# A change to a kernel

A Trainium2 kernel in raw Bass. Each change is traced through the code before it is run; then its result is given, and at the end why.

## The inputs

From the reference program:

~~~python
D_MODEL = 2048
BATCH = 1
SEQ = 256
DEPTH = 1
MEM_LEN = 256
A_HEADS = 6
A_HEAD_DIM = 128
A_KV_RANK = 256
IDX_HEADS = 16
IDX_DIM = 64
TOPK_MAX = 256
Q_BLOCK = 128
B_HEADS = 12
B_KV_HEADS = 2
B_HEAD_DIM = 64
WINDOW = 128
BAND_BLOCK = 128
C_HEADS = 4
C_HEAD_DIM = 128
NUM_BUCKETS = 32
MAX_DISTANCE = 128
EPS = 1e-6
A_WIDTH = A_HEADS * A_HEAD_DIM
B_WIDTH = B_HEADS * B_HEAD_DIM
B_KV_WIDTH = B_KV_HEADS * B_HEAD_DIM
C_WIDTH = C_HEADS * C_HEAD_DIM
N_BRANCH = 3
IN_SIZES = (A_WIDTH, A_KV_RANK, IDX_HEADS * IDX_DIM, IDX_DIM, IDX_HEADS, A_WIDTH,
            B_WIDTH, B_KV_WIDTH, B_KV_WIDTH, B_WIDTH,
            C_WIDTH, C_WIDTH,
            N_BRANCH * D_MODEL)
IN_COLS = sum(IN_SIZES)
N_META = 16
POOL_WIDTH = D_MODEL // 2
POOL_WINDOWS = (2, 4, 8, 16)
N_POOL_GROUPS = len(POOL_WINDOWS)
POOL_GROUP_DIM = POOL_WIDTH // N_POOL_GROUPS
CONV_WIDTH = D_MODEL // 2
CONV_KERNEL = 31
D_FF = 4 * D_MODEL
IN_COLS_2 = POOL_WIDTH + 2 * CONV_WIDTH + 2 * D_MODEL
def setup_inputs(seed=0):
    out = dict(first_inputs(seed))
    for name, value in second_inputs(seed + 1).items():
        if name != "x":
            out[name + "_2"] = value
    return out
def setup_inputs(seed=0):
    import zlib
    import numpy as np
    out = dict(_drawn_inputs(seed))
    spreads = {}
    factors = {'norm_g': 2.907,
     'kv_norm_g': 8.0,
     'idx_k_ln_g': 4.277,
     'idx_k_ln_b': 7.786,
     'q_norm_a': 8.0,
     'k_norm_a': 8.0,
     'q_norm_b': 8.0,
     'k_norm_b': 8.0,
     'sinks_b': 200.0,
     'mem_norm_g': 8.0,
     'q_norm_c': 8.0,
     'k_norm_c': 8.0,
     'gate_bias': 8.0,
     'b_dw_2': 200.0,
     'conv_ln_b_2': 200.0,
     'meta_2': 6.211,
     'g_pre_mix_2': 8.0,
     'pool_scale_2': 8.0,
     'conv_ln_g_2': 64.0,
     'g_post_mix_2': 8.0,
     'g_pre_mlp_2': 8.0,
     'g_post_mlp_2': 8.0}
    for name, (base, spread) in spreads.items():
        noise = np.random.default_rng([zlib.crc32(name.encode()), seed]).standard_normal(out[name].shape)
        drawn = base * np.exp(spread * noise) if base else spread * noise
        out[name] = __import__('jax').numpy.asarray(drawn.astype(out[name].dtype))
    for name, factor in factors.items():
        out[name] = (out[name] * factor).astype(out[name].dtype)
    return out
~~~

## The kernel

This version passes the check below. Parts that the changes do not touch are left out, as marked.

~~~python
import math
from contextlib import ExitStack
import numpy as np
import concourse.bass as bass
from concourse import mybir
F32 = mybir.dt.float32
F32R = mybir.dt.float32r
ALU = mybir.AluOpType
ACT = mybir.ActivationFunctionType
AX = mybir.AxisListType.X
P = 128
D = 2048
KT = D // P
T = 256
META = 16
TM = T + META
# ... lines 17 to 32 left out
STAGES = 8
COPIES = 16
PAIRS = 4
# ... lines 36 to 50 left out
N0 = sum(n for _, n in ROWS0)
# ... lines 52 to 62 left out
    return [int(np.argmax(b == k)) for k in range(BUCKETS)] + [T]
class Chain:
    def __init__(self, eng, sem):
        self.eng, self.sem, self.n, self.term = eng, sem, 0, 0
    def __call__(self, ins):
        ins.then_inc(self.sem, 1)
        self.n += 1
        self.eng.wait_ge(self.sem, self.n + self.term)
    def put(self, ins):
        ins.then_inc(self.sem, 1)
        self.n += 1
def repeat(eng, count, unroll, body, chain=None, links=0):
    whole = count // unroll
    start = 0
    if whole >= 2:
        n0 = chain.n if chain else 0
        with eng.Fori(0, whole) as i:
            if chain:
                chain.term = i * links
            for u in range(unroll):
                body(i, u)
        if chain:
            assert chain.n - n0 == links, (chain.n - n0, links)
            chain.n, chain.term = n0 + whole * links, 0
        start = whole * unroll
# ... lines 88 to 95 stand in the diff
        self.ready, self.rows, self.by_rows = ready, rows, cols == ROW
class Job:
    def __init__(self, steps, parts, unroll, by_tile=0, in_turns=0, sevens=()):
        self.steps, self.parts, self.unroll, self.by_tile, self.sevens = steps, parts, unroll, by_tile, sevens
        self.pieces = [(p, pn, sum(p.slabs[:q]), kt, q == len(p.slabs) - 1) for pn, p in enumerate(parts) for q, kt in enumerate(p.slabs)]
        if in_turns:
            self.pieces.sort(key=lambda piece: (piece[2], piece[1]) if piece[2] < in_turns else (in_turns + piece[1], piece[2]))
        self.kinds = [None] * len(self.pieces)
        if sevens:
            whole = {(pn, k // 2): (p, pn, k, kt, last) for p, pn, k, kt, last in self.pieces}
            listed = []
            for pairs in SEVEN_ORDER:
                if pairs[0] in sevens:
                    (a, b), pair = (whole[pn, pairs[0]] for pn in range(2)), pairs[0]
                    listed += [(a, LEFT), (b, RIGHT), (a, OUTER), (a, INNER)]
                else:
                    listed += [(whole[pn, pair], None) for pn in range(2) for pair in pairs]
            self.pieces, self.kinds = [piece for piece, _ in listed], [kind for _, kind in listed]
        self.ends = {piece[1]: idx for idx, piece in enumerate(self.pieces)}
        self.S = len(self.pieces)
    def place(self, slab0, group0):
        self.slab0, self.group0 = slab0, group0
        return slab0 + self.steps * self.S, group0 + self.steps * len(self.parts)
    def slab(self, i, u, idx):
        n = self.slab0 + u * self.S + idx
        return n + i * (self.unroll * self.S), n
    def group(self, i, u, part):
        g = self.group0 + u * len(self.parts) + part
        last = self.slab0 + u * self.S + self.ends[part]
        return g + i * (self.unroll * len(self.parts)), g % 2, last + i * (self.unroll * self.S)
def build(nc, A, out):
    ctx = ExitStack()
    with ctx:
        ctx.enter_context(nc.sbuf_tensor("arena", [P, 53200], F32))
        BASE = 16512
        def at(name, kb, shape, dt=F32):
# ... lines 132 to 135 left out
        w_high = at("w_high", 32, [P, PAIRS, SLAB, GROUP], F32R)
        w_low = at("w_low", 48, [P, PAIRS, SLAB, GROUP], F32R)
        stage_rows = at("stage_rows", 0, [P, STAGES, 2, ROW])
        high_rows = at("high_rows", 32, [P, PAIRS, 2, ROW], F32R)
        low_rows = at("low_rows", 48, [P, PAIRS, 2, ROW], F32R)
# ... lines 141 to 148 left out
        tmp = at("tmp", 76.5, [P, 2, 2 * TM])
# ... lines 150 to 217 left out
        f_sums = at("f_sums", Z + 32, [P, len(SEVENS), 2, 4, P], F32R)
        f_raw = at("f_raw", 72.25, [P, 4, P])
        z_at = ((Z + 44, Z + 46, Z + 80, Z + 82), (Z + 116, Z + 118, Z + 120, 80.75))
        z_rows = [[at(f"z_rows{step}{b}", kb, [P, ROW]) for b, kb in enumerate(places)] for step, places in enumerate(z_at)]
# ... lines 222 to 242 left out
        issued, high_done, split_done, used, acc_free = sem("issued"), sem("high_done"), sem("split_done"), sem("used"), sem("acc_free")
        act_link, dve_link, pool_link = sem("act_link"), sem("dve_link"), sem("pool_link")
        S = {}
        def s(name):
            if name not in S:
                S[name] = sem(name)
            return S[name]
        starts = bucket_starts()
        A = {n: (v[0] if v.shape[0] == 1 else v) for n, v in A.items()}
# ... lines 252 to 263 left out
        INDEX_AT = {"early": {21: 0, 22: 2, 25: 4, 26: 6, 29: 8, 30: 10}, "late": {0: 12, 1: 14}}
# ... lines 265 to 270 left out
        def unit_table(stage):
            return {name: {at[stage]: UNITS[first + i] for i, at in enumerate(places)} for name, (first, places) in PLACES.items()}
# ... lines 273 to 284 left out
        def rs_col(kind, i=0):
            return rs[:, RS[kind] + i:RS[kind] + i + 1]
        def stages(table, n, lag):
            return table.get(n - lag)
# ... lines 289 to 312 left out
        class Tokens:
            def __init__(self, pair, first):
                self.pair, self.first = pair, first
            def __getitem__(self, at):
                _, k, half, cols = at
                return self.pair[:, k, half, self.first + cols.start:self.first + cols.stop]
# ... lines 319 to 331 left out
        for w, b, slabs, before in (("w_up_a", 0, 3, 0), ("w_up_c", 2, 2, 3), ("w_up_b", 1, 3, 5)):
# ... lines 333 to 343 left out
                                 by_rows(A["w_pool_out_2"], 0, [2] * 4, y_pair, ("y_pair_ready", 0))], 4)),
            ("conv_out", Job(4, [by_rows(A["w_conv_out_2"], 0, [2] * 4, conv_pair, ("conv_ready", 0))], 4)),
            ("w_o_2", Job(4, [by_rows(A["w_o_2"], 0, [2] * 8, m_pair, ("m_ready", 0))], 2, LAST)),
        ]
        for q in range(4):
            def up_part(group):
                return Part(A["w_up_2"], q * D + group * GROUP, full, rhs_of(u2), ("pair_ready", 24))
            if q == 0:
                order.append(("w_up_first", Job(1, [by_rows(A["w_up_2"], 0, [2] * 8, u2, ("pair_ready", 24))], 1)))
            order.append((f"w_up{q}", Job(6, [up_part(2)], 2) if q == 0 else Job(8, [up_part(0)], 2)))
            if q < 3:
                order.append((f"w_down{q}", Job(2, [Part(A["w_down_2"], half * ROW, [2] * 8, None, ("f_ready", 8 * q), cols=ROW, stride=2 * ROW, row0=q * KT, rows=f_pair)
                                                    for half in range(2)], 2, sevens=SEVENS)))
            else:
                order.append((f"w_down{q}", Job(4, [Part(A["w_down_2"], 0, [2] * 8, None, ("f_ready", 8 * q), cols=ROW, stride=ROW, row0=q * KT, rows=f_pair)], 2, LAST)))
        slab0 = group0 = 0
        for name, job in order:
            slab0, group0 = job.place(slab0, group0)
            jobs[name], job.name = job, name
        names = [name for name, _ in order]
        stream_of_slabs = [(job, step, idx) for _, job in order for step in range(job.steps) for idx in range(job.S)]
        SPREAD_AT = (5, 8, 11, 14, 17, 20, 23, 26)
        SUMS_BEFORE = {}
        for name, job in order:
            for step in range(job.steps):
# ... lines 369 to 375 stand in the diff
        def load_slab(sp, job, i, u, idx):
            step = i * job.unroll + u
            n, n_static = job.slab(i, u, idx)
            p, _, k, kt, _ = job.pieces[idx]
            slot = n_static % STAGES
            if job.kinds[idx] in (OUTER, INNER):
                return
            sp.wait_ge(split_done, n + 1)
            sp.sem_inc(issued, 1)
            rows = slice((p.row0 + k) * P, (p.row0 + k + kt) * P)
            src = p.w[rows, bass.ds(p.col0 + step * p.stride, p.cols)] if p.stride else p.w[POOL_ORDER[step], :, :]
            sp.dma_start((stage_rows if p.by_rows else stage)[:, slot, 0:kt, 0:p.cols], src.rearrange("(k p) n -> p k n", p=P)).then_inc(landed[slot], 16)
        def round_high(act, job, i, u, idx):
            n, n_static = job.slab(i, u, idx)
            p, _, k, kt, _ = job.pieces[idx]
            slot, pr = n_static % STAGES, n_static % PAIRS
            act.wait_ge(landed[slot], 16 * (n_static // STAGES + 1) + i * (16 * (job.unroll * job.S // STAGES)))
            if job is jobs["w_up_first"] and idx < 3:
                act.activation(first_high[:, idx], stage_rows[:, slot], ACT.Copy).then_inc(high_done, 1)
                return
            act.wait_ge(used, n + 1)
            src, high = (stage_rows, high_rows) if p.by_rows else (stage, w_high)
            k_from = 1 if job.kinds[idx] == RIGHT else 0
            act.activation(high[:, pr, k_from:kt, 0:p.cols], src[:, slot, k_from:kt, 0:p.cols], ACT.Copy).then_inc(high_done, 1)
        def subtract_low(dve, job, i, u, idx):
            n, n_static = job.slab(i, u, idx)
            p, _, k, kt, _ = job.pieces[idx]
            slot, pr = n_static % STAGES, n_static % PAIRS
            if isinstance(n, int) and n in SUMS_BEFORE:
                weight_sums(dve, *SUMS_BEFORE[n])
            dve.wait_ge(high_done, n + 1)
            if job is jobs["w_up_first"] and idx < 3:
                dve.tensor_tensor(first_low[:, idx], stage_rows[:, slot], first_high[:, idx].bitcast(F32), ALU.subtract).then_inc(split_done, 1)
                return
            src, high, low = (stage_rows, high_rows, low_rows) if p.by_rows else (stage, w_high, w_low)
            k_from = 1 if job.kinds[idx] == RIGHT else 0
            dve.tensor_tensor(low[:, pr, k_from:kt, 0:p.cols], src[:, slot, k_from:kt, 0:p.cols],
                              high[:, pr, k_from:kt, 0:p.cols].bitcast(F32), ALU.subtract).then_inc(split_done, 1)
        def weight_sums(dve, kind, n):
            left, right, outer, inner = (2 * ((n + e) % STAGES) for e in range(4))
            if kind == OUTER:
                slab_landed(dve, n)
                slab_landed(dve, n + 1)
                dve.wait_ge(split_done, n + 2 + 1)
                ends = stage_tiles[:, left:left + 4:3, :] if left < right else stage_tiles[:, right + 1:left + 1:left - right - 1, :]
                dve.tensor_tensor(stage_tiles[:, outer:outer + 2, :], ends,
                                  stage_tiles[:, right:right + 1, :].to_broadcast([P, 2, ROW]), ALU.add).then_inc(landed[(n + 2) % STAGES], 16)
            elif kind == "first_inner":
                slab_landed(dve, n + 2)
                dve.wait_ge(split_done, n + 3 + 1)
                dve.tensor_tensor(stage_tiles[:, inner, :], stage_tiles[:, outer if left < right else outer + 1, :], stage_tiles[:, right + 1, :], ALU.add).then_inc(s("inner_sum"), 1)
            else:
                dve.wait_ge(s("inner_sum"), 1 + sevens_before(n))
                dve.tensor_tensor(stage_tiles[:, inner + 1, :], stage_tiles[:, inner, :], stage_tiles[:, left + 1, :], ALU.add).then_inc(landed[(n + 3) % STAGES], 16)
        def sevens_before(n):
            return sum(1 for at, (kind, _) in SUMS_BEFORE.items() if kind == INNER and at < n)
        def stream(eng, split, name, body=None, chain=None, links=0, beside=None, lead=None, hold=0, at_once=False):
            job = jobs[name]
            tail = -(-PAIRS // job.S)
            def step(i, u, known):
                for idx, (_, part, _, _, last) in enumerate(job.pieces):
                    ahead = u * job.S + idx + PAIRS
                    at = (i * job.unroll + u) * job.S + idx if lead or hold else 0
                    if lead:
                        lead(at)
                    if at_once and last and body:
                        body(i, u, part)
                    if hold and at >= job.steps * job.S - hold:
                        pass
                    elif known:
                        n = job.slab0 + i * job.unroll * job.S + ahead
                        if n < len(stream_of_slabs):
                            j2, s2, idx2 = stream_of_slabs[n]
                            split(eng, j2, s2 // j2.unroll, s2 % j2.unroll, idx2)
                    else:
                        split(eng, job, i, ahead // job.S, ahead % job.S)
                    if last and body and not at_once:
                        body(i, u, part)
                    if beside:
                        beside((i * job.unroll + u) * job.S + idx)
            count = job.steps - tail
            looped = 0 if beside or count // job.unroll < 2 else count // job.unroll * job.unroll
            if looped:
                repeat(eng, looped, job.unroll, lambda i, u: step(i, u, False), chain, links * job.unroll)
            for n in range(looped, job.steps):
                step(n // job.unroll, n % job.unroll, True)
        def by_tile(pe, job, i, u, between):
            pieces = list(enumerate(job.pieces))[-job.by_tile:]
            for t in range(2):
                for idx, (p, part, k0, kt, _) in pieces:
                    n, n_static = job.slab(i, u, idx)
                    pr = n_static % PAIRS
                    _, bank, _ = job.group(i, u, part)
# ... lines 469 to 474 left out
                    for k in range(kt):
                        final = k0 + k == sum(p.slabs) - 1
# ... lines 477 to 481 left out
                    if t == 1:
                        mm.then_inc(used, 1)
# ... lines 484 to 487 left out
        def first_by_tile(pe, job, between):
            g, bank, _ = job.group(0, 0, 0)
            pe.wait_ge(acc_free, g + 1)
            for t in range(2):
                for idx in range(4):
                    n, n_static = job.slab(0, 0, idx)
                    p, _, k0, kt, _ = job.pieces[idx]
# ... lines 495 to 500 left out
                    high_src, low_src = (first_high[:, idx], first_low[:, idx]) if idx < 3 else (high_rows[:, n_static % PAIRS], low_rows[:, n_static % PAIRS])
# ... lines 502 to 506 left out
                    if t == 1:
                        mm.then_inc(used, 1)
                    between(t, idx)
        def multiply(pe, job, i, u, beside=None, between=None, first_slab=None):
            for idx, (p, part, k0, kt, last) in enumerate(job.pieces):
                if job.by_tile and i * job.unroll + u == job.steps - 1 and idx >= job.S - job.by_tile:
                    if idx == job.S - job.by_tile:
# ... lines 514 to 520 left out
                if job.kinds[idx]:
                    seven_products(pe, job, i, u, idx, n)
                    if beside:
                        beside((i * job.unroll + u) * job.S + idx)
                    continue
                g, bank, _ = job.group(i, u, part)
                if k0 == 0:
                    pe.wait_ge(acc_free, g + 1)
                pr = n_static % PAIRS
# ... lines 530 to 535 left out
                for k in range(kt if p.rows else 0):
                    if by_k:
                        by_k(idx, k)
                    first, final = k0 + k == 0, last and k == kt - 1
                    high, low = (v[:, pr, k, 0:p.cols] for v in ((high_rows, low_rows) if p.by_rows else (w_high, w_low)))
                    for t in range(2):
                        bk = acc[:, 2 * bank + t, 0:p.cols]
                        x_high, x_low = (p.rows[:, k0 + k, half, t * P:(t + 1) * P] for half in range(2))
                        pe.matmul(bk, x_high, high, start=first, stop=False)
                        pe.matmul(bk, x_high, low, start=False, stop=False)
                        mm = pe.matmul(bk, x_low, high, start=False, stop=final)
                for j in range(0 if p.rows else p.cols // P):
# ... lines 548 to 550 left out
                    if p.width:
                        for k in range(kt):
                            first, final = k0 + k == 0, last and k == kt - 1
                            a, b = p.rhs(k0 + k if p.stride else 2 * POOL_ORDER[u] + k)
                            dst = bk[:, 0:p.width]
                            pe.matmul(dst, tile(w_high, k), b, start=first, stop=False)
# ... lines 557 to 566 left out
                mm.then_inc(used, 1)
                if beside:
                    beside((i * job.unroll + u) * job.S + idx)
        def seven_products(pe, job, i, u, idx, n):
            p, _, k0, _, _ = job.pieces[idx]
            kind, pr, pair = job.kinds[idx], n % PAIRS, k0 // 2
            turned = 1 if (n - 2) % STAGES == STAGES - 1 else 0
            e, step = SEVENS.index(pair), int(job.name[-1]) * job.steps + i * job.unroll + u
            (_, one, _), (_, two, _) = (job.group(i, u, part) for part in range(2))
            if kind == LEFT:
                pe.wait_ge(s("f_sums_ready"), len(SEVENS) * int(job.name[-1]) + e + 1)
                if e == 0 and step:
                    if step <= 2:
                        pe.wait_ge(s("z_copied"), 4 * step)
                    else:
                        pe.wait_ge(s("z_summed"), 4 * (step - 2))
# ... lines 583 to 586 left out
            products = {LEFT: [(0, x1, aux[:, 0, :], True), (1, x2, acc[:, 2 * one, :], False)],
                        RIGHT: [(1, sums[3], acc[:, 2 * two, :], False)],
                        OUTER: [(turned, sums[1], aux[:, 1, :], True), (1 - turned, sums[0], aux[:, 3, :], True)],
                        INNER: [(0, sums[2], aux[:, 2, :], True), (1, x4, acc[:, 2 * one + 1, :], False)]}[kind]
            for k, (x_high, x_low), bk, own in products:
# ... lines 592 to 594 left out
                mm = pe.matmul(bk, x_low, high, start=False, stop=own and e == len(SEVENS) - 1)
            mm.then_inc(used, 1)
        def group_done(eng, job, i, u, part=0):
            g, bank, last = job.group(i, u, part)
            eng.wait_ge(used, PAIRS + last + 1)
# ... lines 600 to 606 left out
        def _(sp):
# ... lines 608 to 612 left out
            for name in names:
                job = jobs[name]
                if name == "mem_kv":
                    xr = x_of_rows
                    for n in range(job.S):
# ... lines 618 to 627 left out
                        for c, lo, hi in MEM_AFTER.get(n, ()):
# ... lines 629 to 638 left out
                if job.sevens:
                    for step in range(job.steps):
                        for idx in range(job.S):
                            load_slab(sp, job, step // job.unroll, step % job.unroll, idx)
                    continue
                repeat(sp, job.steps, job.unroll, lambda i, u: [load_slab(sp, job, i, u, idx) for idx in range(job.S)])
# ... lines 645 to 650 left out
        def _(pool):
# ... lines 652 to 670 left out
            for r in range(P // COPIES):
                first = r * COPIES
                pool.wait_ge(used, PAIRS + jobs["early"].slab0 + READ_AT + 2 * r)
                pool.dma_start(toep[first:first + COPIES, :, :],
                               bass.AP(bias_dram, P - 1 - first, [[3 * P - 1, COPIES], [3 * P * COPIES, NB], [1, T]])).then_inc(s("toep_in"), 16)
# ... lines 676 to 688 left out
            def gated(first, src, gates, tiles):
                for r in range(tiles // 2):
                    q = first + r
# ... lines 692 to 737 left out
            pool.wait_ge(used, PAIRS + jobs["conv_out"].slab0)
            pool.dma_start(mix_gain[:], A["g_post_mix_2"].partition_broadcast(P)).then_inc(s("gains_in"), 16)
            pool.wait_ge(s("gains_in"), 16)
            pool.wait_ge(used, PAIRS + jobs["w_up3"].slab0)
# ... lines 742 to 749 left out
        def _(act):
            def rounding(name, body=None, beside=None, at_once=False):
                stream(act, round_high, name, body, beside=beside, at_once=at_once)
# ... lines 753 to 762 left out
            def high_unit(pair, gain, q, first):
# ... lines 764 to 794 left out
            def mem_evacuate(step, dst):
                banks, group = group_done(act, jobs["mem_kv"], 0, 0, step)
# ... lines 797 to 799 left out
                act.wait_ge(s("mem_rows"), 2 * step + 2)
# ... lines 801 to 860 left out
            def index_steps(name, n):
                first = stages(INDEX_AT[name], n, 0)
                for h in () if first is None else (first, first + 1):
# ... lines 864 to 867 left out
            def head_steps(name, n):
# ... lines 869 to 881 left out
                for h in stages(LOGITS_AT[name], n, 1) or ():
                    kind, c = HEADS[h]
                    l, _ = logits_of(h)
# ... lines 885 to 944 left out
            def beside_late(name):
                def steps(n):
# ... lines 947 to 955 left out
                    p = SCALE_AT.get(n - 3)
# ... lines 957 to 968 left out
                    r = SILU_AT.get(n)
# ... lines 970 to 979 left out
            def silu(name, first, steps, gates, rounds, n):
                r = {0: 0, 1: 1, 4: 2}.get(n, rounds)
                if r < rounds:
                    if r == 0:
                        act.wait_ge(s("gate_used"), steps)
                    silu_step(first + r, gates, r)
            def gate_groups(name, n0, split_before, beside):
                def body(i, u, part):
# ... lines 988 to 995 left out
                    for t in range(2):
                        act.wait_ge(s("gate_in"), 2 * n + t + 1)
                        act.activation(gate[:, t, 0:ROW], tmp[:, t, 0:ROW], ACT.Sigmoid).then_inc(s("sig_ready"), 1)
# ... lines 999 to 1008 left out
            def merged_high(name, n):
                r = MERGED_AT[name].get(n)
# ... lines 1011 to 1030 left out
            def residual_squares(n):
                r = SQUARES_AT.get(n)
# ... lines 1033 to 1041 left out
            def residual_high(name, n):
                r = RESIDUAL_AT[name].get(n)
# ... lines 1044 to 1062 left out
            def d_high(name, n):
                q = D_AT[name].get(n)
# ... lines 1065 to 1068 left out
                act.activation(d_pair[:, 2 * g:2 * g + 2, 0, :], tmp[:, q % 2, 0:2 * T].rearrange("p (a t) -> p a t", a=2), ACT.Copy).then_inc(s("d_high"), 1)
            rounding("glu_in", glu_body, beside_values)
            rounding("pools", beside=lambda n: d_high("pools", n))
            def layer_norm_steps(n):
# ... lines 1073 to 1078 left out
                q = LN_ACT.get(n - 1)
                if q is not None:
                    conv_high(q)
                q = LN_ACT.get(n)
# ... lines 1083 to 1121 left out
            def mix_high(name, n):
                r = MIXED_AT[name].get(n)
# ... lines 1124 to 1126 left out
            rounding("conv_gates", gate_b_body, lambda n: d_high("conv_gates", n), at_once=True)
# ... lines 1128 to 1134 left out
            def mixed_body(i, u, part):
# ... lines 1136 to 1138 left out
                banks, _ = group_done(act, jobs["w_o_2"], i, u)
# ... lines 1140 to 1146 left out
            def last_mixed(n):
# ... lines 1148 to 1151 left out
                t = {28: 0, 31: 1}.get(n)
# ... lines 1153 to 1160 left out
                _, bank, _ = jobs["w_o_2"].group(1, 1, 0)
# ... lines 1162 to 1187 left out
            def beside_up0(n):
                if n == 0:
                    for q in range(2):
                        high_turned(f_pair, q, q, "f_turned", "f_high")
                square_residual(n)
# ... lines 1193 to 1204 left out
            def copy_z(q):
                job = jobs[f"w_down{q}"]
                inner = max(idx for idx, kind in enumerate(job.kinds) if kind == INNER)
                def beside(n):
                    step, idx = n // job.S, n % job.S
                    for b in {inner: (0, 1), inner + 2: (2, 3)}.get(idx, ()):
                        act.wait_ge(used, PAIRS + job.slab0 + step * job.S + inner + 1)
                        act.activation(z_rows[step][b][:], aux[:, b, :], ACT.Copy).then_inc(s("z_copied"), 1)
                return beside
            for q in range(4):
                rounding(f"w_up{q}", beside=beside_up0 if q == 0 else None)
                rounding(f"w_down{q}", last_down if q == 3 else None, beside=copy_z(q) if q == 0 else None)
        @block.tensor
        def _(pe):
            def products(name, beside=None, between=None, first=None):
                job = jobs[name]
                if beside:
                    for step in range(job.steps):
                        multiply(pe, job, step // job.unroll, step % job.unroll, beside, between, None if step else first)
                    return
                repeat(pe, job.steps, job.unroll, lambda i, u: multiply(pe, job, i, u))
            def keep_running(count, bank):
                for _ in range(count):
                    pe.transpose(aux[:, bank, P:2 * P], ident[:], ident[:])
            pe.sem_inc(used, PAIRS)
# ... lines 1230 to 1232 left out
            def turn_unit(src, q, first):
                if q >= 4:
                    pe.wait_ge(s("pair_ready"), first + q - 3)
# ... lines 1236 to 1256 left out
            products("mem_kv", beside_mem, first=first_products)
            products("ikw")
            def sum_steps(name, n):
                for i in SUM_AT[name].get(n, ()):
# ... lines 1261 to 1289 left out
            def index_steps(name, n):
                first = stages(INDEX_AT[name], n, 0)
                for h in () if first is None else (first, first + 1):
# ... lines 1293 to 1391 left out
            def beside_late(name):
                def steps(n):
# ... lines 1394 to 1396 left out
                    p = SCALE_AT.get(n - 2)
# ... lines 1398 to 1423 left out
            def merged_turn(name, n):
                r = MERGED_AT[name].get(n)
# ... lines 1426 to 1434 left out
            def residual_turn(name, n):
                r = RESIDUAL_AT[name].get(n)
# ... lines 1437 to 1468 left out
            def mix_turn(name, n):
                r = MIXED_AT[name].get(n)
# ... lines 1471 to 1492 left out
            def turn_f(n):
                if n == 0:
                    pe.wait_ge(s("f_rows"), 2)
                    for q in range(2):
                        pe.wait_ge(s("pair_ready"), 24 + q + 5)
                        turn_rows(tmp, q, q, "f_turned")
# ... lines 1499 to 1511 left out
            for q in range(4):
                products(f"w_up{q}", turn_f if q == 0 else None)
                products(f"w_down{q}", lambda n: None)
        @block.vector
        def _(dve):
# ... lines 1517 to 1532 left out
            def chain_var(c, *parts):
                for kind, first, src, inv_d, eps in parts:
                    n = src.shape[-1]
                    link.put(dve.tensor_scalar(rs[:, RS[kind] + first:RS[kind] + first + n], src, inv_d, eps, ALU.mult, ALU.add))
# ... lines 1537 to 1549 left out
            def low_unit(pair, gain, q, first):
                dve.wait_ge(s("pair_high"), 2 * (first + q) + 2)
# ... lines 1552 to 1582 left out
            def splitting(name, body, links=0, beside=None, at_once=False):
                stream(dve, subtract_low, name, body, link, links, beside, at_once=at_once)
# ... lines 1585 to 1617 left out
            splitting("ikw", ikw_body)
# ... lines 1619 to 1621 left out
            def index_steps(name, n):
                first = stages(INDEX_AT[name], n, 0)
                if first == 0:
                    link(dve.memset(score[:], 0.0))
                for h in () if first is None else (first, first + 1):
# ... lines 1627 to 1633 left out
                if first == IDX_HEADS - 2:
                    dve.wait_ge(s("idx_added"), 2 * IDX_HEADS)
            def topk_steps(n):
                r = TOPK_AT.get(n)
# ... lines 1638 to 1686 left out
            def scale_probs(unit):
# ... lines 1688 to 1694 left out
                for h in unit:
                    l, _ = logits_of(h)
# ... lines 1697 to 1777 left out
            def beside_late(name):
                def steps(n):
# ... lines 1780 to 1786 left out
                    p = SCALE_AT.get(n)
# ... lines 1788 to 1811 left out
            splitting("early", fold_into("early", early), beside=beside_early, at_once=True)
            splitting("kv_up", None)
            splitting("late", fold_into("late", late), beside=beside_late("late"))
            splitting("bkv", None, beside=beside_late("bkv"))
            splitting("late2", fold_into("late2", late, 12), beside=beside_late("late2"))
# ... lines 1817 to 1829 left out
            def gated_product(name, n0, beside):
                job = jobs[name]
                def body(i, u, part):
                    banks, _ = group_done(dve, job, i, u, part)
# ... lines 1834 to 1836 left out
                    if part == 0:
# ... lines 1838 to 1840 left out
                        for t in range(2):
                            dve.tensor_tensor(tmp[:, t, 0:ROW], banks[:, t, :], bias_ring[:, n % 2, :], ALU.add).then_inc(s("gate_in"), 1)
# ... lines 1843 to 1859 left out
                splitting(name, body, beside=beside)
# ... lines 1861 to 1864 left out
            def merged_low(name, n):
                r = MERGED_AT[name].get(n - 1)
# ... lines 1867 to 1869 left out
            def beside_up_b(n):
                r = {3: 0, 4: 1, 6: 2}.get(n)
# ... lines 1872 to 1879 left out
            def wo_body(i, u, part):
                banks, _ = group_done(dve, jobs["w_o"], i, u)
# ... lines 1882 to 1889 left out
            def residual_low(name, n):
                r = RESIDUAL_AT[name].get(n if name == "glu_in" else n - 1)
# ... lines 1892 to 1894 left out
            def beside_wo(n):
                merged_low("w_o", n)
                if n == META_AT + 1:
# ... lines 1898 to 1901 left out
                    v = tmp[:, 0, 0:KT * META].rearrange("p (k t) -> p k t", k=KT)
# ... lines 1903 to 1911 left out
            splitting("w_o", wo_body, beside=beside_wo, at_once=True)
# ... lines 1913 to 1926 left out
            def glu_body(i, u, part):
                banks, _ = group_done(dve, jobs["glu_in"], i, u, part)
# ... lines 1929 to 1940 left out
            def pools_body(i, u, part):
                banks, _ = group_done(dve, jobs["pools"], i, u)
# ... lines 1943 to 1948 left out
            def conv_taps(count):
                for _ in range(count):
# ... lines 1951 to 1965 left out
            def d_steps(name, n):
                q = D_AT[name].get(n - 1)
                if q is not None:
                    g = POOL_ORDER[q]
                    dve.wait_ge(s("d_high"), q + 1)
                    dve.tensor_tensor(d_pair[:, 2 * g:2 * g + 2, 1, :], tmp[:, q % 2, 0:2 * T].rearrange("p (a t) -> p a t", a=2),
                                      d_pair[:, 2 * g:2 * g + 2, 0, :].bitcast(F32), ALU.subtract).then_inc(s("d_ready"), 1)
                q = D_AT[name].get(n)
# ... lines 1974 to 1979 left out
                dve.scalar_tensor_tensor(out=tmp[:, q % 2, 0:2 * T].rearrange("p (a t) -> p a t", a=2),
# ... lines 1981 to 2007 left out
            def layer_norm_steps(n):
# ... lines 2009 to 2036 left out
                q = LN_ACT.get(n)
# ... lines 2038 to 2042 left out
                q = LN_ACT.get(n - 1)
# ... lines 2044 to 2049 left out
            splitting("glu_in", glu_body, beside=beside_values)
            splitting("pools", pools_body, beside=beside_pools)
# ... lines 2052 to 2062 left out
            def conv_out_body(i, u, part):
                r = 4 * i + u
                banks, _ = group_done(dve, jobs["conv_out"], i, u)
# ... lines 2066 to 2073 left out
            def mix_low(name, n):
                r = MIXED_AT[name].get(n - 1)
# ... lines 2076 to 2078 left out
            splitting("conv_gates", grp_body, beside=beside_conv_gates)
            splitting("pool_out", gate_a_body, beside=layer_norm_steps)
            splitting("conv_out", conv_out_body, beside=lambda n: mix_low("conv_out", n))
# ... lines 2082 to 2084 left out
            def mixed_body(i, u, part):
# ... lines 2086 to 2088 left out
                banks, _ = group_done(dve, jobs["w_o_2"], i, u)
# ... lines 2090 to 2096 left out
            _, last_bank, _ = jobs["w_o_2"].group(1, 1, 0)
# ... lines 2098 to 2110 left out
            def last_mixed(n):
# ... lines 2112 to 2114 left out
                t = {28: 0, 31: 1}.get(n)
# ... lines 2116 to 2146 left out
                if n == 0:
                    add_mixed(3, 0)
                    add_mixed(3, 1)
            def first_body(i, u, part):
                banks, _ = group_done(dve, jobs["w_up_first"], i, u)
                for t in range(2):
                    link(dve.tensor_scalar(tmp[:, t, 0:ROW], banks[:, t, :], 0.0, None, ALU.max))
                    dve.tensor_tensor(tmp[:, t, 0:ROW], tmp[:, t, 0:ROW], tmp[:, t, 0:ROW], ALU.mult).then_inc(s("f_rows"), 1)
                dve.sem_inc(acc_free, 1)
            def beside_up0(n):
                if n == 0:
                    for q in range(2):
                        low_turned(f_pair, q, q, "f_high", "f_ready")
            def up_body(name, first=0):
                job = jobs[name]
                def body(i, u, part):
                    banks, _ = group_done(dve, job, i, u, part)
                    g = first + i * job.unroll + u + part
                    u = u + part
                    v = tmp[:, u, 0:2 * T].rearrange("p (a t) -> p a t", a=2)
                    link(fold(dve, v, banks))
                    dve.sem_inc(acc_free, 1)
                    f = tmp[:, u, 0:2 * T]
                    link(dve.scalar_tensor_tensor(out=f, in0=f, scalar=0.0, in1=f, op0=ALU.max, op1=ALU.mult))
# ... lines 2171 to 2179 stand in the diff
                link(dve.tensor_tensor(f_raw[:, 3, :], f[:, 2, :], f_raw[:, 2, :], ALU.subtract))
                link(dve.tensor_copy(f_sums[:, e, 0], f_raw[:]))
                dve.tensor_tensor(f_sums[:, e, 1], f_raw[:], f_sums[:, e, 0].bitcast(F32), ALU.subtract).then_inc(s("f_sums_ready"), 1)
            def down_body(q):
                job = jobs[f"w_down{q}"]
                def body(i, u, part):
                    r = (i * job.unroll + u) * len(job.parts) + part
                    if job.by_tile and r == 3:
                        last_down()
                        return
                    banks, _ = group_done(dve, job, i, u, part)
                    for t in range(2):
                        v = y_rows[:, t, r * ROW:(r + 1) * ROW]
                        if q == 0:
                            dve.tensor_copy(v, banks[:, t, :]).then_inc(s("down"), 1)
                        else:
                            dve.tensor_tensor(v, banks[:, t, :], v, ALU.add).then_inc(s("down"), 1)
                    dve.wait_ge(s("down"), 8 * q + 2 * r + 2)
                    dve.sem_inc(acc_free, 1)
                return body
            def z_spread(step, stage):
                z1, z5, z6, z7 = z_rows[step]
                y11, y21, y12, y22 = (y_rows[:, t, (2 * step + half) * ROW:(2 * step + half + 1) * ROW] for half in range(2) for t in range(2))
                if stage == 0:
                    link(dve.tensor_tensor(y11, y11, z1[:], ALU.add))
                    link(dve.tensor_tensor(z6[:], z1[:], z6[:], ALU.subtract))
                elif stage == 1:
                    link(dve.tensor_tensor(z7[:], z6[:], z7[:], ALU.add))
                    link(dve.tensor_tensor(z6[:], z6[:], z5[:], ALU.add))
                elif stage == 2:
                    link(dve.tensor_tensor(z5[:], z7[:], z5[:], ALU.add))
                    link(dve.tensor_tensor(y12, y12, z6[:], ALU.subtract))
                else:
                    link(dve.tensor_tensor(y21, y21, z7[:], ALU.add))
                    link(dve.tensor_tensor(y22, y22, z5[:], ALU.subtract))
            def sum_z(q):
                job = jobs[f"w_down{q}"]
# ... lines 2217 to 2225 stand in the diff
                                dve.wait_ge(s("z_summed"), 4 * (step + 1))
                        v = z_rows[step][b]
                        dve.tensor_tensor(v[:], aux[:, b, :], v[:], ALU.add).then_inc(s("z_summed"), 1)
                return beside
            def beside_up3(n):
                if n == SPREAD_AT[0]:
                    dve.wait_ge(s("z_summed"), 16)
                if n in SPREAD_AT:
                    z_spread(SPREAD_AT.index(n) // 4, SPREAD_AT.index(n) % 4)
            def last_down():
                dve.wait_ge(s("gains_in"), 32)
                dve.wait_ge(s("row_squared"), 6)
                link(dve.tensor_reduce(out_rest, row_sums[:, :, 0:3], AX, ALU.add))
                link(dve.scalar_tensor_tensor(out=out_rest, in0=out_rest, scalar=1.0 / D, in1=eps_3, op0=ALU.mult, op1=ALU.add))
                _, bank, _ = jobs["w_down3"].group(1, 1, 0)
                cols = slice(3 * ROW, 4 * ROW)
                for t in range(2):
                    if t == 0:
                        dve.wait_ge(s("tile0_done"), 2)
                    else:
                        group_done(dve, jobs["w_down3"], 1, 1)
                    v = y_rows[:, t, cols]
                    dve.tensor_tensor(v, acc[:, 2 * bank + t, :], v, ALU.add).then_inc(s("down"), 1)
                    dve.wait_ge(s("down"), 24 + 7 + t)
                    link.put(dve.tensor_tensor(tmp[:, t, 0:ROW], v, gain_rows[:, cols], ALU.mult))
                    dve.wait_ge(s("row_squared"), 7 + t)
                    dve.tensor_scalar(out_rs[:, t:t + 1], row_sums[:, t, 3:4], 1.0 / D, out_rest[:, t:t + 1], ALU.mult, ALU.add).then_inc(s("chain_var"), 1)
                    dve.wait_ge(s("chain_root"), 11 + t)
                    link(dve.reciprocal(out_rs[:, t:t + 1], out_rs[:, t:t + 1]))
                    for r in range(4):
                        v = y_rows[:, t, r * ROW:(r + 1) * ROW]
                        if r < 3:
                            dve.wait_ge(s("y_scaled"), 2 * r + t + 1)
                        dve.scalar_tensor_tensor(out=v, in0=v if r < 3 else tmp[:, t, 0:ROW], scalar=out_rs[:, t:t + 1],
# ... lines 2260 to 2267 stand in the diff
                    link(dve.tensor_scalar(eps_3, eps_3, 1.0 / D, EPS, ALU.mult, ALU.add))
                    link(dve.scalar_tensor_tensor(out=eps_3, in0=eps_3, scalar=EPS, in1=eps_3, op0=ALU.mult, op1=ALU.mult))
_NAMES = ["x", "mem", "w_in", "w_kv_up", "sinks_b", "w_mem_kv", "w_up_a", "w_up_b", "w_up_c", "gate_bias", "w_o", "meta_2", "w_in_2",
          "w_pool_grp_2", "w_pool_out_2", "w_conv_out_2", "w_o_2", "g_post_mix_2", "w_up_2", "w_down_2", "g_post_mlp_2"]
def by_features(v):
    return np.asarray(v).reshape(-1, P).T
def laid_out(inputs):
    whole = [name for name, _ in ROWS0 + ROWS1]
    columns = [by_features(inputs[name]) for name in whole]
    columns += [np.tile(np.asarray(inputs[name]).reshape(-1), 2)[:, None] for name in HALF_ROWS]
    columns.append(by_features(inputs["w_dw_2"]))
    arrays = {name: inputs[name] for name in _NAMES}
    arrays["params"] = np.concatenate(columns, axis=1)
    arrays["rel_bias_t"] = np.asarray(inputs["rel_bias"]).T
    arrays["mem_t"] = np.asarray(inputs["mem"]).reshape(T, KT, P).transpose(2, 1, 0)
    arrays["meta_t"] = np.asarray(inputs["meta_2"]).reshape(META, KT, P).transpose(2, 1, 0)
    return arrays
def kernel(**inputs):
    import concourse.bacc as bacc
    from concourse.bass_utils import run_bass_kernel_spmd
    nc = bacc.Bacc("TRN2", target_bir_lowering=False, num_devices=1)
    arrays, views = {}, {}
    for name, a in laid_out(inputs).items():
        a = np.ascontiguousarray(a)
        arrays[f"in_{name}"] = a
# ... lines 2293 to 2296 left out
~~~

## The check

Each version is built for the chip and then run in the instruction-level simulator with its race detector on. The run must end, and the outputs must be finite and agree with the reference within bounds. A version can fail by a data race, a semaphore race, a deadlock, NaN or inf, wrong values, a read of memory that it has not written, or a refusal by the build. The simulator fills memory that was never written with NaN and refuses most reads of bytes that still belong to an earlier tile.

## Change 1, to the kernel above

~~~diff
--- before.py
+++ after.py
@@ -88,8 +88,8 @@
     for s in range(start, count):
         body(s // unroll, s % unroll)
 LEFT, RIGHT, OUTER, INNER = "left", "right", "outer", "inner"
-SEVENS = (2, 4, 6)
-SEVEN_ORDER = ((0,), (2,), (1,), (4,), (3,), (6,), (5, 7))
+SEVENS = (2, 5)
+SEVEN_ORDER = ((0, 1), (2,), (3, 4), (5,), (6, 7))
 class Part:
     def __init__(self, w, col0, slabs, rhs, ready=None, width=None, cols=GROUP, stride=GROUP, row0=0, rows=None):
         self.w, self.col0, self.slabs, self.rhs, self.width, self.cols, self.stride, self.row0 = w, col0, slabs, rhs, width, cols, stride, row0
@@ -369,7 +369,7 @@
                 for idx, kind in enumerate(job.kinds):
                     if kind == LEFT:
                         n = job.slab0 + step * job.S + idx
-                        SUMS_BEFORE.update({n - 2: (OUTER, n), n - 1: ("first_inner", n), n: (INNER, n)})
+                        SUMS_BEFORE.update({n - 3: (OUTER, n), n - 2: ("first_inner", n), n - 1: (INNER, n)})
         stage_tiles = stage_rows[:].rearrange("p s k n -> p (s k) n")
         def slab_landed(eng, n):
             eng.wait_ge(landed[n % STAGES], 16 * (n // STAGES + 1))
@@ -2171,9 +2171,16 @@
                     hi, lo = f_pair[:, bass.ds(g * 2, 2), 0, :], f_pair[:, bass.ds(g * 2, 2), 1, :]
                     link(dve.tensor_copy(hi, v))
                     dve.tensor_tensor(lo, v, hi.bitcast(F32), ALU.subtract).then_inc(s("f_ready"), 1)
-                    if name != "w_up3" and g in SEVENS:
-                        feature_sums(int(name[-1]), SEVENS.index(g), f.rearrange("p (b t) -> p b t", b=4))
                 return body
+            def sums_up(q):
+                first = 0 if q else 2
+                def beside(n):
+                    if q == 0:
+                        beside_up0(n)
+                    g = first + n // 4
+                    if n % 4 == 3 and g in SEVENS:
+                        feature_sums(q, SEVENS.index(g), tmp[:, (n // 4) % 2, 0:2 * T].rearrange("p (b t) -> p b t", b=4))
+                return beside
             def feature_sums(q, e, f):
                 link(dve.tensor_tensor(f_raw[:, 0:2, :], f[:, 0:4:3, :], f[:, 1:2, :].to_broadcast([P, 2, P]), ALU.subtract))
                 link(dve.tensor_tensor(f_raw[:, 2, :], f_raw[:, 1, :], f[:, 0, :], ALU.add))
@@ -2217,9 +2224,9 @@
                 inner = max(idx for idx, kind in enumerate(job.kinds) if kind == INNER)
                 def beside(n):
                     step, idx = n // job.S, n % job.S
-                    for b in {inner: (0, 1), inner + 1: (2, 3)}.get(idx, ()):
-                        if idx == inner and b == 0:
-                            dve.wait_ge(used, PAIRS + job.slab0 + n + 1)
+                    for b in {inner + 1: (0, 1), inner + 2: (2, 3)}.get(idx, ()):
+                        if b == 0:
+                            dve.wait_ge(used, PAIRS + job.slab0 + step * job.S + inner + 1)
                             if q == 1:
                                 dve.wait_ge(s("z_copied"), 4 * (step + 1))
                             else:
@@ -2260,8 +2267,8 @@
                                                  in1=h_rows[:, t, r * ROW:(r + 1) * ROW], op0=ALU.mult, op1=ALU.add).then_inc(s("rows_ready"), 1)
             splitting("w_up_first", first_body, beside=beside_first, at_once=True)
             for q in range(4):
-                splitting(f"w_up{q}", up_body(f"w_up{q}", 0 if q else 2), 3, beside=(beside_up0, lambda n: None, lambda n: None, beside_up3)[q])
-                splitting(f"w_down{q}", down_body(q), beside=sum_z(q) if q in (1, 2) else None)
+                splitting(f"w_up{q}", up_body(f"w_up{q}", 0 if q else 2), 3, beside=sums_up(q) if q < 3 else beside_up3, at_once=q < 3)
+                splitting(f"w_down{q}", down_body(q), beside=sum_z(q) if q in (1, 2) else None, at_once=q < 3)
                 if q == 0:
                     dve.wait_ge(s("h2_squared"), 8)
                     link(dve.tensor_reduce(eps_3, sums_3, AX, ALU.add))
~~~

### Trace

1. The hunks in order.
 - `SEVENS` goes from three pairs to (2, 5), and `SEVEN_ORDER` to five entries. This alters `job.pieces`, `job.kinds`, `job.S`, every later `slab0`, the stage slots, and the shape of `f_sums`.
 - `SUMS_BEFORE` keys for a LEFT slab n move from n-2, n-1, n to n-3, n-2, n-1. This touches when DVE runs `weight_sums`, the `stage_tiles` slots, `landed` and `inner_sum`.
 - `feature_sums` leaves `up_body` and goes into a new `sums_up(q)` run as `beside`. It touches `tmp`, `f_raw`, `f_sums` and `f_sums_ready`.
 - `sum_z` moves its reads of `aux` from idx inner and inner+1 to inner+1 and inner+2, with a rewritten `used` wait.
 - The `splitting` calls gain `at_once=q < 3` for up and down jobs, and `sums_up(q)` for q < 3.

2. Piece list. For pairs outside `sevens`, `listed += [(whole[pn, pair], None) for pn in range(2) for pair in pairs]`.
 - (0, 1) gives idx 0-3. (2,) gives LEFT 4, RIGHT 5, OUTER 6, INNER 7. (3, 4) gives 8-11. (5,) gives 12-15. (6, 7) gives 16-19.
 - S = 20, where it was 22. `steps` is 2 and `unroll` is 2, so `count // job.unroll < 2` and the job is unrolled with Python integers; i is 0 throughout.
 - The term `i * (16 * (job.unroll * job.S // STAGES))` is then 0, and the changed S does no harm there. `self.ends` gives part 0 its last piece at 17 and part 1 at 19.
 - Pair 0 still comes first in both parts (idx 0 and 2), so `k0 == 0` still opens both banks.

3. Keys of the sums, with b the `slab0` of `w_down0`. Step 0: LEFT at b+4 gives b+1 (OUTER), b+2 (first_inner), b+3 (INNER). LEFT at b+12 gives b+9, b+10, b+11. Step 1: LEFT at b+24 and b+32 give b+21..23 and b+29..31. No key meets another, so no entry is overwritten.

4. Does the OUTER sum one slab earlier write a stage slot still in use? It waits `dve.wait_ge(split_done, n + 2 + 1)`. The loader uses the same form, `sp.wait_ge(split_done, n + 1)`, to admit slab n to its slot, so the sum asks what a load of slab n+2 would ask: the split of slab n-6. At key n-3 the splits through n-4 have already been issued on DVE. The slab landing waits cover n and n+1, whose loads need the splits of n-8 and n-7. All are earlier on DVE, so the wait can be met.

5. Can first_inner at n-2 proceed? It waits `slab_landed(dve, n + 2)`, the 16 that OUTER's `then_inc(landed[(n + 2) % STAGES], 16)` supplies, and `split_done` at n+4, which admits slot n+3 after the split of n-5. Both come from earlier DVE instructions. It ends with `.then_inc(s("inner_sum"), 1)`.

6. Is the INNER sum's wait still the right number? It is `dve.wait_ge(s("inner_sum"), 1 + sevens_before(n))`, with `sevens_before` counting entries where `kind == INNER and at < n`. The n passed is the LEFT slab stored in the tuple, while `at` is the key.
 - Before the change the INNER key equalled n, so `at < n` left the entry itself out. The first wait was 1, met by the first increment.
 - After the change the INNER key is n-1. For LEFT b+4 the key is b+3, and b+3 < b+4 holds. The entry counts itself.
 - First trip: `sevens_before(b+4)` = 1, so the wait is 2. By then only first_inner at key b+2 has run, so `inner_sum` is 1.
 - Second trip: LEFT b+12 counts b+3 and b+11, so the wait would be 3 against 2 increments. The last one, on the third down job, is its twelfth: 13 against 12.

7. Can anything else raise `inner_sum` to 2? The only printed increment is in the first_inner branch, on DVE. The next stands before the split of slab b+10, behind the blocked wait in DVE's own instruction stream. The count is fixed when the code is emitted, and `SUMS_BEFORE` has been filled by the loop over `order` before that. A starting increment in a left-out line is not shown; the old first wait of 1 would then not have ordered the sum it guards.

8. Is the blocked wait actually emitted? `subtract_low` runs `weight_sums` when `isinstance(n, int) and n in SUMS_BEFORE`. Slab b+3 is split PAIRS = 4 ahead, at the last piece of `w_up0`. That job has `beside`, so `looped` is 0 and the `known` branch hands integers to `split`. The wait precedes the subtract of slab b+3.
 - DVE stops there, so `split_done` for b+3 never rises. PE cannot get its low part, ACT is held soon after by `used`, and SP by `split_done`. Nothing outside DVE can release it.

9. Remaining places, first `sums_up`. `w_up` jobs have 4 slabs per group by the `n // 4` indexing. For q = 0, g = 2 falls at n = 3 and g = 5 at n = 15, slots `tmp[:, 0]` and `tmp[:, 1]`. With `at_once` the body of that group runs before `beside(n)` in the same step, so `tmp` holds its f values, and the buffer is rewritten only two groups later on the same engine. The last add of f goes through `link`, which waits for completion.
 - For q = 0, g = 2 the sum at n = 3 comes before slab b+3 is reached, so it does not stall first.

10. `at_once` waits. The body for the last piece waits `used` at PAIRS + last + 1, and splits through last+3 have been issued by then, so PE can finish that slab. No cycle arises here.
 - `sum_z`: inner is 15, so the reads fall at idx 16 and 17, both below 20. The wait `PAIRS + job.slab0 + step * job.S + inner + 1` names the end of the INNER product. That is consistent with `copy_z` on ACT, which uses 15 and 17.

11. `weight_sums` slices: `left < right`, or left = 14 and right = 0, which gives `1:15:13`, tiles 1 and 14, with `turned` swapping them. Any new alignment from S = 20 is covered. No operand becomes illegal, and `f_sums` shrinks. No build refusal is visible.

12. Weighing. The off-by-one in `sevens_before` is certain on every schedule: the first INNER sum waits for 2 when only 1 can exist, and the second increment is queued behind it. No race or wrong value is seen ahead of it in the printed lines. The forecast is that DVE blocks before splitting slab 3 of `w_down0`, and the run stops as a deadlock.

Verdict before the run: it deadlocks (chance of passing: 3 in 100).

### Result

The version deadlocked.

~~~text
DeadlockException: Deadlock detected!
simulate(): machine quiescent with 29 timeline(s) still parked — deadlock:
  core 0 I-13984: parked on SemWait { wait: SyncWait { sync_type: semaphore, id: 110, ant_name: Some("split_done"), wait_mode: sem_ge_imm, wait_value: Some(495), wait_reg: None }, receive_overhead_ns: 29 }
  core 0 I-1905: parked on SemWait { wait: SyncWait { sync_type: semaphore, id: 110, ant_name: Some("split_done"), wait_mode: sem_ge_imm, wait_value: Some(495), wait_reg: None }, receive_overhead_ns: 0 }
  core 0 I-19328: parked on SemWait { wait: SyncWait { sync_type: semaphore, id: 255, ant_name: Some("inner_sum"), wait_mode: sem_ge_imm, wait_value: Some(2), wait_reg: None }, receive_overhead_ns: 11 }
  core 0 I-2787: parked on SemWait { wait: SyncWait { sync_type: semaphore, id: 111, ant_name: Some("used"), wait_mode: sem_ge_imm, wait_value: Some(671), wait_reg: None }, receive_overhead_ns: 8 }
  core 0 I-5028: parked on SemWait 
~~~

## Trying a fix

Step 6 found it: I-19328 waits for `inner_sum` 2, the first INNER wait, because `at < n` counts its own entry. Steps 7 and 8 explain the `split_done` 495 waits. The count must compare stored LEFT slabs; the message is cut at I-5028.

~~~diff
--- before.py
+++ after.py
@@ -429,5 +429,5 @@
                 dve.tensor_tensor(stage_tiles[:, inner + 1, :], stage_tiles[:, inner, :], stage_tiles[:, left + 1, :], ALU.add).then_inc(landed[(n + 3) % STAGES], 16)
         def sevens_before(n):
-            return sum(1 for at, (kind, _) in SUMS_BEFORE.items() if kind == INNER and at < n)
+            return sum(1 for kind, left in SUMS_BEFORE.values() if kind == INNER and left < n)
         def stream(eng, split, name, body=None, chain=None, links=0, beside=None, lead=None, hold=0, at_once=False):
             job = jobs[name]
~~~

Comparing stored LEFT slabs makes the twelve waits 1 through 12, each matched by the `first_inner` just before it, whatever key the sum has. No storage or semaphore is added. The stage slots, `f_sums_ready`, `z_copied` and `z_summed` counts agree in the printed lines. The remaining risk is a second fault in code the deadlock kept from running, such as a left-out wait that relied on the old piece order. Chance of passing: 86 in 100.

The patched version passed the check.

The pass confirms that the self-counting entry was the only fault the check meets; the patched version was not run on a chip. The patch cures the fault: each INNER sum still waits for the first_inner sum before it, and the wait counts no longer depend on the keys. The keys must still put each first_inner sum before its INNER sum, so "whatever key the sum has" in the try says too much. It adds no order and gives up no part of the change. The printed lines show no other place to mend.

## Why change 1 failed

The rule comes from the code: a wait for more than all the increments that can come without passing it never ends. Before the change the INNER key was the LEFT slab itself, so `at < n` left the entry out; that equality protected the count. A chip would hang too (not run); the Trainium skill's "Debugging Trainium Hangs" lists unsatisfiable semaphore waits as a cause of hangs.

The trace in hindsight. The forecast was right, and step 6 decided it. Its later counts, 3 against 2 and 13 against 12, also recount correctly.

Step 9 has one false phrase, "The last add of f": that linked instruction is `scalar_tensor_tensor` with `op0=ALU.max, op1=ALU.mult`, a maximum and a multiplication. Its ordering conclusion stands.

Step 8 is wrong in saying that ACT is held by `used`. `round_high` waits for `landed` before `used`, and for slab b+7, an INNER slab, the blocked INNER sum is what raises `landed`, so ACT stops at that wait. Up to slab b+6 its `used` waits ask for no product later than that of slab b+2. The parked `used` 671 fits Pool's wait for `PAIRS + jobs["w_up3"].slab0` instead.

Step 7 left open a starting increment in unseen lines; the parked wait settles that none let it through. The patched version keeps the moved sums, `sums_up` and `at_once`, so the conclusions of steps 4, 5, 9 and 10 fit its pass.

To carry over. When a table's keys are shifted, recheck each function that compares those keys with the unshifted index, and count the first wait against the increments that can come without passing it.
